# A change to a kernel

A Trainium2 kernel in Tile for eight cores. Each change is traced through the code before it is run; then its result is given, and at the end why.

## The inputs

From the reference program:

~~~python
D_MODEL = 1024
BATCH = 1
SEQ = 512
DEPTH = 2
GRID_W = 64
CTX_LEN = 256
HEAD_DIM = 64
BLOCK = 128
EPS = 1e-6
ROPE_THETA = 10000.0
NEG_INF = -1e30
A_HEADS = 4
A_KV_HEADS = 2
WINDOW = 128
B_HEADS = 4
B_Q_RANK = 192
B_KV_RANK = 128
B_NOPE = 64
B_ROPE = 32
B_V = 64
C_HEADS = 4
C_QK = 32
C_V = 64
D_HEADS = 4
D_KV_HEADS = 2
N_EXPERTS = 16
CAPACITY_FACTOR = 2
D_EXPERT = 1024
A_COLS = A_HEADS * HEAD_DIM + 2 * A_KV_HEADS * HEAD_DIM
B_COLS = B_Q_RANK + B_KV_RANK + B_ROPE
C_COLS = 4 * C_HEADS * C_QK + C_HEADS * C_V
D_COLS = D_HEADS * HEAD_DIM + 2 * D_KV_HEADS * HEAD_DIM
IN_COLS = A_COLS + B_COLS + C_COLS + D_COLS
COL_SPLITS = (A_COLS, A_COLS + B_COLS, A_COLS + B_COLS + C_COLS)
MIX_WIDTH = A_HEADS * HEAD_DIM + B_HEADS * B_V + C_HEADS * C_V + D_HEADS * HEAD_DIM
kernel_name = "hybrid_parallel_heads_diffusion_block"
_drawn_inputs = setup_float32
def setup_float32(seed: int = 0) -> dict:
    key = jax.random.key(0)
    ks = jax.random.split(key, 24)
    D, L = D_MODEL, DEPTH
    def nrm(i, shape, s):
        return jax.random.normal(ks[i], shape, jnp.float32) * s
    def gain(i, shape):
        return 1.0 + nrm(i, shape, 0.02)
    return {
        "x": nrm(0, (BATCH, SEQ, D), 1.0),
        "c": nrm(1, (BATCH, D), 1.0),
        "ctx": nrm(2, (BATCH, CTX_LEN, D), 1.0),
        "c_ctx": nrm(3, (D,), 1.0),
        "w_mod": nrm(4, (L, D, 6 * D), 0.5 * D ** -0.5),
        "b_mod": nrm(5, (L, 6 * D), 0.02),
        "g_attn": gain(6, (L, D)),
        "g_ffn": gain(7, (L, D)),
        "w_in": nrm(8, (L, D, IN_COLS), D ** -0.5),
        "a_sink": nrm(9, (L, A_HEADS), 0.5),
        "b_q_norm": gain(10, (L, B_Q_RANK)),
        "b_w_uq": nrm(11, (L, B_Q_RANK, B_HEADS * (B_NOPE + B_ROPE)), B_Q_RANK ** -0.5),
        "b_kv_norm": gain(12, (L, B_KV_RANK)),
        "b_w_ukv": nrm(13, (L, B_KV_RANK, B_HEADS * (B_NOPE + B_V)), B_KV_RANK ** -0.5),
        "c_lambda": nrm(14, (L, 4, C_QK), 0.1),
        "c_subln": gain(15, (L, C_V)),
        "d_q_norm": gain(16, (L, HEAD_DIM)),
        "d_k_norm": gain(17, (L, HEAD_DIM)),
        "w_out": nrm(18, (L, MIX_WIDTH, D), MIX_WIDTH ** -0.5),
        "w_router": nrm(19, (L, D, N_EXPERTS), D ** -0.5),
        "w_gate": nrm(20, (L, N_EXPERTS, D, D_EXPERT), D ** -0.5),
        "w_up": nrm(21, (L, N_EXPERTS, D, D_EXPERT), D ** -0.5),
        "w_down": nrm(22, (L, N_EXPERTS, D_EXPERT, D), D_EXPERT ** -0.5),
        "g_final": gain(23, (D,)),
    }
def setup_float32(seed=0):
    import zlib
    import numpy as np
    out = dict(_drawn_inputs(seed))
    spreads = {}
    factors = {'g_attn': 8.0,
     'g_ffn': 5.832,
     'a_sink': 8.0,
     'b_q_norm': 8.0,
     'b_w_uq': 2.691,
     'b_kv_norm': 8.0,
     'c_lambda': 2.997,
     'c_subln': 8.0,
     'd_q_norm': 8.0,
     'd_k_norm': 8.0,
     'g_final': 2.905}
    for name, (base, spread) in spreads.items():
        noise = np.random.default_rng([zlib.crc32(name.encode()), seed]).standard_normal(out[name].shape)
        drawn = base * np.exp(spread * noise) if base else spread * noise
        out[name] = __import__('jax').numpy.asarray(drawn.astype(out[name].dtype))
    for name, factor in factors.items():
        out[name] = (out[name] * factor).astype(out[name].dtype)
    return out
def setup_inputs():
    return {k: jnp.asarray(v).astype(jnp.bfloat16) for k, v in setup_float32(0).items()}
~~~

## The kernel

This version passes the check below. Parts that the changes do not touch are left out, as marked.

~~~python
import math
import ml_dtypes
import numpy as np
import concourse.bass as bass
from concourse import mybir
C8 = ("core_a", "core_b", "hbm")
G8 = [list(range(8))]
BF, F16, F32 = mybir.dt.bfloat16, mybir.dt.float16, mybir.dt.float32
ALU, ACTF, AX = mybir.AluOpType, mybir.ActivationFunctionType, mybir.AxisListType
P, D, T, NLAT, NCTX = 128, 1024, 96, 64, 32
EPS = 1e-6
DEPTH = 2
CHUNKS_COL = (0, 1, 3, 4)
NKB = 13
NVH = 12
VW = 129
def input_shard_spec():
    return {
        "x": (None, C8, None),
        "ctx": (None, C8, None),
        "c": (None, C8),
        "c_ctx": (C8,),
        "w_mod": (None, C8, None),
        "w_gate": (None, C8, None, None),
        "w_up": (None, C8, None, None),
        "w_down": (None, C8, None, None),
    }
# ... lines 28 to 43 left out
def window_masks():
    ms = np.zeros((8, P, 8, 16, 4), np.float32)
    for r in range(8):
        q = r * 64 + np.arange(64)
        k = np.arange(512)
        bad = np.abs(k[None, :] - q[:, None]) > 128
        m = np.where(bad, -1e30, 0.0)
        mk = m.reshape(64, 8, 4, 16).transpose(0, 1, 3, 2)
        ms[r, :64], ms[r, 64:] = mk, mk
    return ms.astype(ml_dtypes.bfloat16)
def kernel(tc, ins, outs):
    nc = tc.nc
    V, S, PE, PL, SY = nc.vector, nc.scalar, nc.tensor, nc.gpsimd, nc.sync
    def bc(ap, shape, *axes):
        for a in axes:
            ap = ap.unsqueeze(a)
        return ap.to_broadcast(shape)
# ... lines 61 to 70 left out
    sel_d = nc.inline_tensor(sel_np, name="sel")
    iota_np = np.tile(np.arange(64, dtype=np.float32)[None] - 1000.0, (P, 1))
    iota_d = nc.inline_tensor(iota_np, name="iotam")
    def pool(name, bufs=1, **kw):
        return tc.tile_pool(name=name, bufs=bufs, **kw)
    with pool("const") as cst, pool("wslot", 5) as wsl, pool("wfix") as wfx, pool("small", 2) as sm:
        psum = {}
        class Banks:
            def __init__(self, name, pairs, singles, proj=0):
                self.cm = pool(name, space=bass.MemoryType.PSUM)
                self.n = (pairs, singles, proj)
            def __enter__(self):
                psum["p"], psum["n"] = self.cm.__enter__(), self.n
            def __exit__(self, *a):
                self.cm.__exit__(*a)
        def big():
            return psum["p"].tile([P, 1024], F32, name="big", tag="big", bufs=psum["n"][0])
        def one(shape=None, dt=F32):
            return psum["p"].tile(shape or [P, 512], dt, name="one", tag="one", bufs=psum["n"][1])
        def pjt():
            return psum["p"].tile([P, 512], F32, name="pj", tag="pj", bufs=psum["n"][2])
        def gate(dst, ev):
            PL.tensor_copy(dst, ev)
        pid = SY.partition_id()
        ccb = cst.tile([P, 2], BF, name="ccb")
        SY.dma_start(out=ccb[:, 0:1], in_=ins["c"][:, :].rearrange("a p -> p a"))
        SY.dma_start(out=ccb[:, 1:2], in_=ins["c_ctx"][:].unsqueeze(1))
        wm = [wsl.tile([P, 8192], BF, name="wslot") for _ in range(2)]
        xin = wm[0][0:T, 6144:7168]
        SY.dma_start(out=xin[0:64, :], in_=ins["x"][0])
        SY.dma_start(out=xin[64:96, :], in_=ins["ctx"][0])
        SY.dma_start(out=wm[0][:, 0:2048], in_=ins["w_mod"][0, :, 0:2048])
        c16 = cst.tile([P, 3 * P], BF, name="c16")
        SY.dma_start(out=c16[:], in_=cst16_d[:, :])
        identb, trib, onesb = c16[:, 0:P], c16[:, P:2 * P], c16[:, 2 * P:3 * P]
        id32 = cst.tile([P, P], F32, name="id32")
        SY.dma_start(out=id32[:], in_=id32_d[:, :])
        rows = cst.tile([P, P], BF, name="rows")
        SY.dma_start(out=rows[0:16, :], in_=ins["g_attn"][:, :].rearrange("l (a b) -> (l a) b", b=P))
        SY.dma_start(out=rows[16:32, :], in_=ins["g_ffn"][:, :].rearrange("l (a b) -> (l a) b", b=P))
        SY.dma_start(out=rows[32:128, :], in_=ins["b_mod"][:, :].rearrange("l (a b) -> (l a) b", b=P))
        rows2 = cst.tile([8, P], BF, name="rows2")
        def win_src(l):
            return ins["w_in"][l].rearrange("(k p) c -> p k c", p=P)
        def load_bd(l):
            wbc = wfx.tile([P, 8, 1120], BF, name="wbc")
            return [wbc, None]
        def load_ad():
            return wsl.tile([P, 8, 1024], BF, name="wslot")
        def dma_b(w, l):
            SY.dma_start(out=w[0][:, :, 0:352], in_=win_src(l)[:, :, 512:864])
        def dma_d(w, l):
            SY.dma_start(out=w[1][:, :, 512:1024], in_=win_src(l)[:, :, 1632:2144])
        def dma_a(w, l):
            SY.dma_start(out=w[1][:, :, 0:512], in_=win_src(l)[:, :, 0:512])
        def dma_c(w, l):
            SY.dma_start(out=w[0][:, :, 352:864], in_=win_src(l)[:, :, 864:1376])
            SY.dma_start(out=w[0][:, :, 864:1120], in_=win_src(l)[:, :, 1376:1632])
        def load_b(l):
            uq = wfx.tile([P, 2, 384], BF, name="uq")
            SY.dma_start(out=uq[:, 0, :], in_=ins["b_w_uq"][l, 0:128])
            SY.dma_start(out=uq[0:64, 1, :], in_=ins["b_w_uq"][l, 128:192])
            ukv = wfx.tile([P, 512], BF, name="ukv")
            SY.dma_start(out=ukv[:], in_=ins["b_w_ukv"][l])
            return uq, ukv
        def load_wout(l, ev=None):
            w = wfx.tile([P, 8, D], BF, name="wout")
            s = ins["w_out"][l].rearrange("(k p) c -> p k c", p=P)
            if ev is not None:
                gate(w[:, 0:8:2, 0:1], bc(ev, [P, 4, 1], 1))
            for q in range(4):
                SY.dma_start(out=w[:, 2 * q:2 * q + 2, :], in_=s[:, 2 * q:2 * q + 2, :])
            return w
        def load_exp(l, i, ev=None):
            e, nm = divmod(i, 3)
            w = wsl.tile([P, 8, D], BF, name="wslot")
            s = ins[("w_gate", "w_up", "w_down")[nm]][l, e].rearrange("(k p) c -> p k c", p=P)
            if ev is not None:
                gate(w[:, 0:8:2, 0:1], bc(ev, [P, 4, 1], 1))
            for q in range(4):
                SY.dma_start(out=w[:, 2 * q:2 * q + 2, :], in_=s[:, 2 * q:2 * q + 2, :])
            return w
        rope = cst.tile([T, 96], F32, name="rope")
        SY.dma_start(out=rope[:], in_=rope_d[bass.ds(pid * T, T), :])
        bn_b = cst.tile([T, 2, 320], BF, name="bn_b")
        SY.dma_start(out=bn_b[:, :, 0:192], in_=ins["b_q_norm"][:, :].partition_broadcast(T))
        SY.dma_start(out=bn_b[:, :, 192:320], in_=ins["b_kv_norm"][:, :].partition_broadcast(T))
        win = load_bd(0)
        win[1] = load_ad()
        dma_b(win, 0)
        wb = load_b(0)
        dma_d(win, 0)
        dn_b = cst.tile([T, 2, 2, 64], BF, name="dn_b")
        SY.dma_start(out=dn_b[:, 0], in_=ins["d_q_norm"][:, :].partition_broadcast(T))
        SY.dma_start(out=dn_b[:, 1], in_=ins["d_k_norm"][:, :].partition_broadcast(T))
        cos64, sin64, cos32, sin32 = rope[:, 0:32], rope[:, 32:64], rope[:, 64:80], rope[:, 80:96]
        ones32 = cst.tile([P, P], F32, name="ones32")
        V.memset(ones32[:], 1.0)
        mhalf = cst.tile([P, 8], F32, name="mhalf")
        V.memset(mhalf[:], -0.5)
        NS = (64, 32)
        qA = [cst.tile([P, 2, 4, n], F16, name="qA%d" % n) for n in NS]
        qD = [cst.tile([P, 2, 4, n], F16, name="qD%d" % n) for n in NS]
        qB = [cst.tile([P, 2, 4, n], F16, name="qB%d" % n) for n in NS]
        qC = [cst.tile([P, 2, 4, 2, n], F16, name="qC%d" % n) for n in NS]
        qR = [cst.tile([T, 4, n], F16, name="qR%d" % n) for n in NS]
        for q in qC:
            PL.memset(q[:], 0.0)
        cols = cst.tile([P, P], F32, name="cols")
        mods = cst.tile([P, 2, 48, 2], F32, name="mods")
        xT = cst.tile([P, 8, T], F32, name="xT")
        cc4 = cst.tile([P, 4], BF, name="cc4")
        ident16 = cst.tile([P, P], F16, name="ident16")
        dn, sub = dn_b, cst.tile([T, 2, 64], F32, name="sub")
        neglam = cst.tile([T, 2], F32, name="neglam")
        wr = cst.tile([P, 2, 8, 16], F32, name="wr")
        wrm = cst.tile([P, 2, 8, 2, 16], F32, name="wrm")
        rbias = cst.tile([T, 2, 16], F32, name="rbias")
        snk = cst.tile([P, 2, 3], F32, name="snk")
        nsnk = cst.tile([P, 2, 3], F32, name="nsnk")
        maskS = cst.tile([P, 512], BF, name="maskS")
        iotam = cst.tile([P, 64], F32, name="iotam")
        cols2 = cst.tile([P, 8], F32, name="cols2")
        lam_init = [0.8 - 0.6 * math.exp(-0.3 * l) for l in range(2)]
        def mod_mm(dst, jobs):
            pt = one()
            for n, (w, c0) in enumerate(jobs):
                PE.matmul(pt[:, 4 * n:4 * n + 4], lhsT=w[:, c0:c0 + 128], rhs=cc4[:], start=True, stop=True)
            V.tensor_reduce(dst, pt[:, 0:4 * len(jobs)].rearrange("p (n h c) -> p n c h", h=2, c=2), AX.X, ALU.add)
        def gains(l, which):
            sc = mods[:, l, 8 + 24 * which:16 + 24 * which, :]
            g = cols[:, 16 * which + 8 * l:16 * which + 8 * l + 8]
            V.scalar_tensor_tensor(sc, sc, 1.0, bc(g, [P, 8, 2], 2), ALU.add, ALU.mult)
        def allgather_mod(dst, mine):
            with tc.collective(replica_groups=G8, shared_outs=[dst[:]], sems=1) as cc:
                inc = cc.remote_dma_broadcast_einops(dst[:], mine[:].rearrange("p a b -> p (a b)"), remote_sem=cc.sems[0], repeat="R p f -> S p R f")
                cc.wait_inc(cc.sems[0], inc, acquire=[dst[:]])
        def late_small(pj):
            rb = wm[1][:, 6144:6400].rearrange("p (l k e) -> p l k e", l=2, k=8)
            SY.dma_start(out=rb, in_=ins["w_router"][:, :, :].rearrange("l (k p) e -> p l k e", p=P))
            PL.tensor_copy(wr[:], rb)
            SY.dma_start(out=rows2[:], in_=ins["g_final"][:].rearrange("(a b) -> a b", b=P))
            SY.dma_start(out=maskS[:], in_=ms_d[bass.ds(pid * P, P), :])
            SY.dma_start(out=iotam[:], in_=iota_d[:, :])
            sub_b = wm[1][0:T, 6656:6784].rearrange("p (a b) -> p a b", a=2)
            lam_b = wm[1][0:T, 6400:6656].rearrange("p (a b c) -> p a b c", a=2, b=4)
            snk_b = wm[1][:, 6784:6792]
            SY.dma_start(out=snk_b, in_=ins["a_sink"][:, :].rearrange("a b -> (a b)").partition_broadcast(P))
            SY.dma_start(out=sub_b, in_=ins["c_subln"][:, :].partition_broadcast(T))
            SY.dma_start(out=lam_b, in_=ins["c_lambda"][:, :, :].partition_broadcast(T))
            lt = pj.tile([T, 2, 2, 32], F32, name="lt", tag="bd", bufs=2)
            lv = lam_b.rearrange("p l (a b) c -> p l a b c", b=2)
            PL.tensor_tensor(lt[:], lv[:, :, :, 0, :], lv[:, :, :, 1, :], ALU.mult)
            ls = cst.tile([T, 2, 2], F32, name="ls")
            V.tensor_reduce(ls[:], lt[:], AX.X, ALU.add)
            S.activation(ls[:], ls[:], ACTF.Exp)
            PL.tensor_tensor(neglam[:], ls[:, :, 1], ls[:, :, 0], ALU.subtract)
            for l in range(2):
                PL.tensor_scalar(neglam[:, l:l + 1], neglam[:, l:l + 1], -lam_init[l], 1.0, ALU.add, ALU.mult)
                PL.tensor_scalar(sub[:, l], sub_b[:, l], 1.0 - lam_init[l], 1.0, ALU.mult, ALU.mult)
            sv = snk_b.rearrange("p (l k j) -> p l k j", l=2, k=2)
            for j in range(2):
                PL.tensor_copy(snk[64 * j:64 * j + 64, :, 0:2], sv[64 * j:64 * j + 64, :, :, j])
            for kv in range(2):
                for j in range(2):
                    p0 = 64 * kv + 32 * j
                    PL.tensor_copy(snk[p0:p0 + 32, :, 2:3], sv[p0:p0 + 32, :, kv, j:j + 1])
            PL.tensor_scalar(nsnk[:], snk[:], -8.0, 1.0, ALU.mult, ALU.mult)
        def rsqrt_(t, v, scale, bias):
            u = sm.tile([t.shape[0], t.free_size()], F32, name="rsu%d" % t.free_size(), bufs=2)
            V.tensor_scalar(u[:], v, scale, bias, ALU.mult, ALU.add)
            PL.tensor_tensor(t, u[:], mhalf[0:t.shape[0], 0:t.free_size()], ALU.pow)
        rcn = cst.tile([T, 1], F32, name="rcn")
        class Norm:
            def __init__(self, w, actp, **kw):
                self.w = w
                self.sq = actp.tile([P, 8, T], F32, name="sq", **kw)
                self.pt = one()
            def chunk(self, d0, n):
                sq = self.sq[:, d0:d0 + n, 0:self.w]
                S.activation(sq, xT[:, d0:d0 + n, 0:self.w], ACTF.Square)
                if n == 2:
                    V.tensor_tensor(sq[:, 0], sq[:, 0], sq[:, 1], ALU.add)
                else:
                    V.tensor_tensor(sq[:, 0:2], sq[:, 0:2], sq[:, 2:4], ALU.add)
                    V.tensor_tensor(sq[:, 0], sq[:, 0], sq[:, 1], ALU.add)
                PE.matmul(self.pt[0:self.w, 0:1], lhsT=sq[:, 0], rhs=ones32[:, 0:1], start=(d0 == 0), stop=(d0 + n == 8))
            def done(self):
                rsqrt_(rcn[0:self.w], self.pt[0:self.w, 0:1], 1.0 / D, EPS)
        def residual(po, l, g0, d0, n, w, actp):
            pv_ = po[:, 0:128 * n].rearrange("p (n c) -> p n c", c=128)
            for sg in range(2 if w == T else 1):
                a, b = ((0, 64), (64, 96))[sg]
                tmp = actp.tile([P, n, b - a], F32, name="tmp%d" % sg, bufs=1)
                V.tensor_tensor(tmp[:], pv_[:, :, a:b], bc(mods[:, l, g0 + d0:g0 + d0 + n, sg], [P, n, b - a], 2), ALU.mult)
                (PL if sg else V).tensor_tensor(xT[:, d0:d0 + n, a:b], xT[:, d0:d0 + n, a:b], tmp[:], ALU.add)
        def split(hi, lo, src):
            S.copy(hi, src)
            V.tensor_tensor(lo, src, hi, ALU.subtract)
        scale = {"A": 0.125, "D": 0.125, "B": 96.0 ** -0.5, "C": 32.0 ** -0.5}
        KB = {"B": (0, 0), "D": (0, 5), "A": (1, 0), "C": (1, 2)}
        VB = {"B": (0, 0), "D": (0, 4), "A": (1, 0), "C": (1, 2)}
        NK = (7, 6)
        for l in range(DEPTH):
# ... lines 275 to 279 left out
            with pool("attn%d" % l) as at:
                hq = at.tile([P, 2, 8, T], F16, name="hq")
                hh, hl = hq[:, 0], hq[:, 1]
                xs = hq[0:T].rearrange("p a b c -> p (a b c)")[:, 0:D]
                lg = at.tile([T, 16], F32, name="lg")
                banks = Banks("psq%d" % l, 0, 4, 4)
                banks.__enter__()
                with pool("norm%d" % l) as nm_:
                    if l == 0:
                        ccs = nm_.tile([P, 2], F32, name="ccs")
                        S.activation(ccs[:], ccb[:], ACTF.Exp, scale=-1.0)
                        V.tensor_scalar(ccs[:], ccs[:], 1.0, None, ALU.add)
                        V.reciprocal(ccs[:], ccs[:])
                        V.tensor_tensor(ccs[:], ccs[:], ccb[:], ALU.mult)
                        V.tensor_copy(cc4[:, 0:2], ccs[:])
                        V.tensor_tensor(cc4[:, 2:4], ccs[:], cc4[:, 0:2], ALU.subtract)
                        mp0 = nm_.tile([P, 16, 2], F32, name="mp0")
                        ma0 = nm_.tile([P, 8, 32], F32, name="ma0")
                        mod_mm(mp0[:], [(wm[0], 128 * j) for j in range(16)])
                        allgather_mod(ma0, mp0)
                        pt = one([P, P], BF)
                        PE.transpose(pt[:], rows[:], identb)
                        V.tensor_copy(cols[:], pt[:])
                        PL.memset(rows[:], 0.0)
                        V.tensor_copy(ident16[:], identb)
                        pt = one([P, 8, T], BF)
                        for k in range(8):
                            PE.transpose(pt[:, k, :], xin[:, 128 * k:128 * k + 128], identb[0:T, 0:T])
                        V.tensor_copy(xT[:, 0:4], pt[:, 0:4])
                        S.copy(xT[:, 4:8], pt[:, 4:8])
                    if l == 0:
                        sqr = nm_.tile([T, D], F32, name="sqr")
                        rc0 = nm_.tile([T, 1], F32, name="rc0")
                        S.activation(sqr[:], xin, ACTF.Square, accum_out=rc0[:])
                        rsqrt_(rcn[:], rc0[:], 1.0 / D, EPS)
                    dgn = nm_.tile([T, T], F32, name="dgn")
# ... lines 316 to 332 left out
                    xg_ = nm_.tile([P, 8, T], F32, name="xg_")
                    h32 = nm_.tile([P, 8, T], F32, name="h32")
# ... lines 335 to 342 left out
                with pool("kv%d" % l) as kvt:
                    kT = [kvt.tile([P, NK[x], 8, T], F16, name="kT%d" % x) for x in range(2)]
                    vg = [kvt.tile([P, 6, 6 * VW], F16, name="vg%d" % x) for x in range(2)]
                    ksend1 = kvt.tile([P, NK[1], T], F16, name="ksend1")
                    vsend1 = kvt.tile([T, 6, VW], F16, name="vsend1")
                    with pool("proj%d" % l) as pj:
                        def proj(dst, wt, c0, n):
                            i = 0
                            for hx in (hh, hl):
                                for k in range(8):
                                    PE.matmul(dst, lhsT=hx[:, k, :], rhs=wt[:, k, c0:c0 + n], start=(i == 0), stop=(i == 15))
                                    i += 1
                        ksend = [pj.tile([P, NK[0], T], F16, name="ksend0"), ksend1]
                        vsend = [pj.tile([T, 6, VW], F16, name="vsend0"), vsend1]
# ... lines 357 to 359 left out
                        def vput(kind, src, n):
                            x, h0 = VB[kind]
                            S.copy(vsend[x][:, h0:h0 + n, 0:64], src)
                            V.tensor_tensor(vsend[x][:, h0:h0 + n, 65:129], src, vsend[x][:, h0:h0 + n, 0:64], ALU.subtract)
                        def do_rope(dst1, dst2, src, cos, sin, H, half):
                            t1 = pj.tile([T, 512], F32, name="rt1", tag="rt1", bufs=2)
                            t2 = pj.tile([T, 512], F32, name="rt2", tag="rt2", bufs=1)
                            a = t1[:, 0:H * 2 * half].rearrange("p (h s d) -> p h s d", h=H, s=2)
                            b = t2[:, 0:H * 2 * half].rearrange("p (h s d) -> p h s d", h=H, s=2)
                            V.tensor_tensor(a, src, bc(cos, [T, H, 2, half], 1, 1), ALU.mult)
                            V.tensor_tensor(b, src, bc(sin, [T, H, 2, half], 1, 1), ALU.mult)
                            PL.tensor_tensor(dst1, a[:, :, 0], b[:, :, 1], ALU.subtract)
                            PL.tensor_tensor(dst2, b[:, :, 0], a[:, :, 1], ALU.add)
                        def place(kind, qf, kf, qt, d):
                            nq, nk = qf.shape[1], kf.shape[1]
                            x, kb = KB[kind]
                            krow = pj.tile([T, nk, 2, d], F16, name="krow%d" % (nk * d), bufs=2 if nk == 2 else 1)
                            S.copy(krow[:, :, 0], kf)
                            V.tensor_tensor(krow[:, :, 1], kf, krow[:, :, 0], ALU.subtract)
                            qrow = pj.tile([T, 2, nq, 2, d], F16, name="qrow", tag="qrow", bufs=2)
                            qd = bc(qf, [T, nq, 2, d], 2)
                            S.copy(qrow[:, 0], qd)
                            V.tensor_tensor(qrow[:, 1], qd, qrow[:, 0], ALU.subtract)
                            nb = nk * 2 * d // 128
                            kr_ = krow[:].rearrange("p a b c -> p (a b c)")
                            qr_ = qrow[:].rearrange("p s a b c -> p (s a b c)")
                            pk = one([P, nb, T], F16)
                            for i in range(nb):
                                PE.transpose(pk[:, i], kr_[:, 128 * i:128 * i + 128], ident16[0:T, 0:T])
                            S.copy(ksend[x][:, kb:kb + nb].rearrange("p a (i t) -> p a t i", t=6), pk[:].rearrange("p a (t i) -> p a t i", t=6))
                            pq = one([P, 2, 4, T], F16)
                            for i in range(8):
                                PE.transpose(pq[:, i // 4, i % 4], qr_[:, 128 * i:128 * i + 128], ident16[0:T, 0:T])
                            for sg in range(ns):
                                a, b = ((0, 64), (64, 96))[sg]
                                eng = (S.copy, V.tensor_copy)[sg] if not last else V.tensor_copy
                                if kind == "C":
                                    for ab in range(2):
                                        r = slice(64 * ab, 64 * ab + 64)
                                        eng = V.tensor_copy if ab else S.copy
                                        for hl_ in range(2):
                                            eng(qt[sg][r, hl_, :, ab, :], pq[r, hl_, :, a:b])
                                else:
                                    eng(qt[sg][:], pq[:, :, :, a:b])
                        def exchange(x):
                            with tc.collective(replica_groups=G8, shared_outs=[kT[x][:], vg[x][:]], sems=2) as cc:
                                i1 = cc.remote_dma_broadcast_einops(kT[x][:], ksend[x][:], remote_sem=cc.sems[0], repeat="R p a c -> S p a R c")
                                i2 = cc.remote_dma_broadcast_einops(vg[x][:], vsend[x][:].rearrange("p h d -> p (h d)"), remote_sem=cc.sems[1],
                                                                    repeat="R (t i) c -> S (R i) t c", sizes={"t": 6, "i": 16})
                                cc.wait_inc(cc.sems[0], i1, acquire=[kT[x][:]])
                                cc.wait_inc(cc.sems[1], i2, acquire=[vg[x][:]])
                        pB = pjt()
                        proj(pB[0:T, 0:352], wbc, 0, 352)
                        junk = pj.tile([T, 384], F32, name="junk", tag="bd", bufs=2)
                        bl = pj.tile([T, 384], F32, name="bl", tag="bd", bufs=2)
                        bs = pj.tile([T, 2], F32, name="bs")
# ... lines 416 to 420 left out
                        lr = pj.tile([T, 2, 320], F16, name="lr")
# ... lines 422 to 426 left out
                        lT = pj.tile([P, 2, 3, T], F16, name="lT")
                        S.copy(lT[:, :, 0::2], pt[:, :, 0::2, 0:T])
                        V.tensor_copy(lT[0:64, :, 1], pt[0:64, :, 1, 0:T])
                        kr = pj.tile([T, 32], F32, name="kr")
# ... lines 431 to 443 left out
                        qr = pj.tile([T, 4, 2, 16], F32, name="qr")
                        do_rope(qr[:, :, 0], qr[:, :, 1], pqv[:, :, 64:96].rearrange("p h (s d) -> p h s d", s=2), cos32, sin32, 4, 16)
                        place("B", pqv[:, :, 0:64], pkvv[:, :, 0], qB, 64)
                        rst = pj.tile([T, 5, 3, 32], F16, name="rst")
# ... lines 448 to 463 left out
                        dsq = pj.tile([T, 6, 64], F32, name="dsq", tag="bd", bufs=2)
                        pDv = pD[0:T, 0:384].rearrange("p (h d) -> p h d", d=64)
                        S.activation(dsq[:], pDv, ACTF.Square)
                        ds_ = pj.tile([T, 6], F32, name="ds_")
                        V.tensor_reduce(ds_[:], dsq[:], AX.X, ALU.add)
                        rsqrt_(ds_[:], ds_[:], 1.0 / 64, EPS)
                        dnr = pj.tile([T, 6, 64], F32, name="dnr", tag="bd", bufs=2)
                        V.tensor_tensor(dnr[:], pDv, bc(ds_[:], [T, 6, 64], 2), ALU.mult)
                        PL.tensor_tensor(dnr[:, 0:4], dnr[:, 0:4], bc(dn[:, 0, l, :], [T, 4, 64], 1), ALU.mult)
                        PL.tensor_tensor(dnr[:, 4:6], dnr[:, 4:6], bc(dn[:, 1, l, :], [T, 2, 64], 1), ALU.mult)
                        vput("D", pD[0:T, 384:512].rearrange("p (h d) -> p h d", d=64), 2)
                        def qk64(kind, src, qt):
                            ro = pj.tile([T, 6, 2, 32], F32, name="ro", tag="rrow", bufs=1)
                            do_rope(ro[:, :, 0], ro[:, :, 1], src, cos64, sin64, 6, 32)
                            rv_ = ro[:].rearrange("p h s d -> p h (s d)")
                            place(kind, rv_[:, 0:4], rv_[:, 4:6], qt, 64)
                        qk64("D", dnr[:].rearrange("p h (s d) -> p h s d", s=2), qD)
                        exchange(0)
                        pA = pjt()
# ... lines 483 to 489 left out
                        if l == 0:
                            mp1 = at.tile([P, 80, 2], F32, name="mp1")
                            mod_mm(mp1[:], [(wm[0], 128 * j) for j in range(16, 48)] + [(wm[1], 128 * j) for j in range(48)])
                        rc = pj.tile([T, 16, 2, 16], F32, name="rc", tag="rrow", bufs=1)
# ... lines 494 to 498 left out
                        if l == 0:
                            late_small(pj)
                    banks.__exit__(None, None, None)
                    with pool("sdp%d" % l) as ap_, Banks("psa%d" % l, 2, 4):
                        om = ap_.tile([T, D], F32, name="om")
                        oc = ap_.tile([T, 4, 2, 64], F32, name="oc")
                        if l == 0:
                            ma1 = ap_.tile([P, 8, 160], F32, name="ma1")
                            allgather_mod(ma1, mp1)
# ... lines 508 to 515 left out
                        def flat(ap):
                            return ap.rearrange("p b c -> p (b c)")
                        def scores(kind, g, lat):
# ... lines 519 to 548 left out
                            nm = ap_.tile([P, 1], F32, name="nm", bufs=3)
# ... lines 550 to 552 left out
                            if kind == "A":
                                V.tensor_tensor(nm[:], nm[:], nsnk[:, l, sidx:sidx + 1], ALU.min)
                                se = ap_.tile([P, 1], F32, name="se", bufs=4)
                                S.activation(se[:], nm[:], ACTF.Exp, bias=snk[:, l, sidx:sidx + 1], scale=scale[kind])
                            nms = ap_.tile([P, 1], F32, name="nms", bufs=3)
                            V.tensor_scalar(nms[:], nm[:], scale[kind], None, ALU.mult)
                            n = parts[-1][1]
                            pr = ap_.tile([P, 768], F16, name="pr", bufs=2)
                            rd = ap_.tile([P, 1], F32, name="rd", bufs=4)
# ... lines 562 to 566 left out
                        def probs(kind, g, lat, x, vh, pr, rd):
                            pT = ap_.tile([P, 6, P], F16, name="pT", bufs=2)
                            pt = one([P, 6, P], F16)
                            c0 = 512 if lat else 0
                            cols_ = ([pr[:, t:512:4] for t in range(4)] if lat else []) + [pr[:, c0 + t:c0 + 256:2] for t in range(2)]
                            for i, c in enumerate(cols_):
                                PE.transpose(pt[:, i], c, ident16[:])
                            if lat:
                                S.copy(pT[:, 0:3], pt[:, 0:3])
                                V.tensor_copy(pT[:, 3:6], pt[:, 3:6])
                            else:
                                V.tensor_copy(pT[:, 0:2], pt[:, 0:2])
                            return pT
                        def values(kind, g, lat, x, vh, pr, rd, pT):
                            nkt = range(6) if lat else range(4, 6)
                            nv = len(vh)
                            pov = one()[:, 0:nv * 64].rearrange("p (h d) -> p h d", d=64)
                            for ti, t in enumerate(nkt):
                                for part, c0 in enumerate((0, 65)):
                                    PE.matmul(pov, lhsT=pT[:, ti, :], rhs=vgv[x][:, t, vh[0]:vh[0] + nv, c0:c0 + 64], start=(ti == 0 and part == 0), stop=(ti == len(nkt) - 1 and part == 1))
                            ncombo = 2 if lat else 4
                            rw = 64 if lat else 32
                            for c in range(ncombo):
                                if lat:
                                    vb = c if kind == "B" else 0
                                else:
                                    vb = c if kind == "B" else c // 2
                                hidx = (2 * g + c) if lat else ((4 * g + c) if kind == "C" else c)
                                p0 = rw * c
                                d0 = slice(0, 64) if lat else slice(64, 96)
                                if kind == "C":
                                    dst = oc[d0, hidx // 2, hidx % 2, :]
                                else:
                                    m0 = {"A": 0, "B": 256, "D": 768}[kind] + 64 * hidx
                                    dst = om[d0, m0:m0 + 64]
                                if c % 2:
                                    V.tensor_scalar(dst, pov[p0:p0 + rw, vb], rd[p0:p0 + rw], None, ALU.mult)
                                else:
                                    S.activation(dst, pov[p0:p0 + rw, vb], ACTF.Copy, scale=rd[p0:p0 + rw])
                        def differ():
                            cd = ap_.tile([T, 4, 64], F32, name="cd", tag="cd", bufs=2)
                            V.scalar_tensor_tensor(cd[0:w], oc[0:w, :, 1], neglam[0:w, l:l + 1], oc[0:w, :, 0], ALU.mult, ALU.add)
                            cq = ap_.tile([T, 4, 64], F32, name="cq", tag="cd", bufs=2)
                            S.activation(cq[0:w], cd[0:w], ACTF.Square)
                            cs = ap_.tile([T, 4], F32, name="cs")
                            V.tensor_reduce(cs[0:w], cq[0:w], AX.X, ALU.add)
                            rsqrt_(cs[0:w], cs[0:w], 1.0 / 64, EPS)
                            V.tensor_tensor(cd[0:w], cd[0:w], bc(sub[0:w, l, :], [w, 4, 64], 1), ALU.mult)
                            V.tensor_tensor(om[0:w, 512:768].rearrange("p (h d) -> p h d", d=64), cd[0:w], bc(cs[0:w], [w, 4, 64], 2), ALU.mult)
                        mh = ap_.tile([P, 8, T], F16, name="mh")
                        ml = ap_.tile([P, 8, T], F16, name="ml")
                        def collect(c0):
                            pt = one([P, 2, P], F32)
                            for i in range(2):
                                PE.transpose(pt[:, i, 0:w], om[0:w, 128 * (c0 + i):128 * (c0 + i) + 128], id32[0:w, 0:w])
                            split(mh[:, c0:c0 + 2, 0:w], ml[:, c0:c0 + 2, 0:w], pt[:, :, 0:w])
                        def outp(po, dcc, ks, fin):
                            for k in ks:
                                for mx in (mh, ml):
                                    PE.matmul(po[:, 128 * dcc:128 * dcc + w], lhsT=wo[:, k, 128 * dcc:128 * dcc + 128], rhs=mx[:, k, 0:w], start=False,
                                              stop=(fin and k == ks[-1] and mx is ml), skip_group_check=True)
                        units = []
                        for kind, nl, nc_ in (("B", 2, 1), ("D", 2, 1), ("C", 4, 2), ("A", 2, 1)):
                            units += [(kind, g, True) for g in range(nl)]
                            if not last:
                                units += [(kind, g, False) for g in range(nc_)]
# ... lines 633 to 638 left out
                        def rest_of_modulation():
                            sel = ap_.tile([2, T], F32, name="sel")
                            SY.dma_start(out=sel[:], in_=sel_d[:, :])
                            rb2 = ap_.tile([2, 32], F32, name="rb2")
                            V.tensor_reduce(mods[:, 0, 16:48, :].rearrange("p a b -> p (a b)"), ma1[:, :, 0:64].rearrange("p r f -> p f r"), AX.X, ALU.add)
                            V.tensor_reduce(mods[:, 1].rearrange("p a b -> p (a b)"), ma1[:, :, 64:160].rearrange("p r f -> p f r"), AX.X, ALU.add)
                            PL.tensor_tensor(mods[:, 0, 16:48, :], mods[:, 0, 16:48, :], bc(cols[:, 48:80], [P, 32, 2], 2), ALU.add)
                            PL.tensor_tensor(mods[:, 1], mods[:, 1], bc(cols[:, 80:128], [P, 48, 2], 2), ALU.add)
                            gains(0, 1)
                            gains(1, 0)
                            gains(1, 1)
                            pt = one()
                            for ll in range(2):
                                for sg in range(2):
                                    PL.tensor_tensor(wrm[:, ll, :, sg], wr[:, ll], bc(mods[:, ll, 32:40, sg], [P, 8, 16], 2), ALU.mult)
                                for k in range(8):
                                    PE.matmul(pt[0:2, 16 * ll:16 * ll + 16], lhsT=mods[:, ll, 24 + k, 0:2], rhs=wr[:, ll, k, :], start=(k == 0), stop=(k == 7))
                            V.tensor_copy(rb2[:], pt[0:2, 0:32])
                            pt = one()
                            PE.matmul(pt[0:T, 0:32], lhsT=sel[:], rhs=rb2[:], start=True, stop=True)
                            V.tensor_copy(rbias[:], pt[0:T, 0:32].rearrange("p (l e) -> p l e", l=2))
                        A_, B_ = {}, {}
                        nu = len(real)
                        for i in range(nu + 2):
# ... lines 663 to 666 left out
                            if i >= 2:
                                values(*A_[i - 2], B_[i - 2])
                                if l == 0 and i == 9:
                                    rest_of_modulation()
# ... lines 671 to 676 left out
                                if i - 2 == nu - 1:
                                    ahead = [j for j in due if tail[j] in "BD"]
                                    for j in ahead:
                                        due.remove(j)
                                        collect({"B": 2, "D": 6}[tail[j]])
                                    po = big()
                                    for z in range(2):
                                        PE.matmul(po[:, 512 * z:512 * z + 512], lhsT=rows[:], rhs=bc(identb, [P, 4, P], 1), start=True, stop=False, skip_group_check=True)
# ... lines 685 to 707 left out
                with pool("ffn%d" % l) as ff, Banks("psf%d" % l, 2, 4):
                    KEY = ((0, 4, 64),) if last else ((0, 4, 64), (4, 6, 32))
                    oneh = [ff.tile([P, b - a, 2, n], F16, name="oneh%d" % n) for a, b, n in KEY]
                    sgat = [ff.tile([P, b - a, 2, n], F16, name="sgat%d" % n) for a, b, n in KEY]
                    rm = ff.tile([T, 1], F32, name="rm")
                    V.tensor_reduce(rm[0:w], lg[0:w], AX.X, ALU.max, negate=True)
                    af = ff.tile([T, 16], F32, name="af")
                    rsum = ff.tile([T, 1], F32, name="rsum")
# ... lines 716 to 718 left out
                    ag = ff.tile([P, nt, 2], F32, name="ag")
                    with tc.collective(replica_groups=G8, shared_outs=[ag[:]], sems=1) as cc:
                        inc = cc.remote_dma_broadcast_einops(ag[:], af[0:w], remote_sem=cc.sems[0], rearrange="R (t i) (S e) -> S (R i) t e", sizes={"t": nt, "i": 16, "e": 2})
                        cc.wait_inc(cc.sems[0], inc, acquire=[ag[:]])
                    xg = ff.tile([P, nt, D], F16, name="xg", tag="xgsc")
                    with tc.collective(replica_groups=G8, shared_outs=[xg[:]], sems=1) as cc:
                        inc = cc.remote_dma_broadcast_einops(xg[:], xs[0:w], remote_sem=cc.sems[0], repeat="R (t i) c -> S (R i) t c", sizes={"t": nt, "i": 16})
                        cc.wait_inc(cc.sems[0], inc, acquire=[xg[:]])
                    if not last:
                        ev = ag[:, 0, 0:1]
# ... lines 729 to 736 left out
                    rank = ff.tile([P, nt, 2], F32, name="rank")
                    rj = ff.tile([P, 512], F32, name="rj")
                    rk = ff.tile([P, 512], F32, name="rk")
                    nag = ff.tile([P, nt], F32, name="nag")
# ... lines 741 to 751 left out
                    msk = ff.tile([P, nt, 2], BF, name="msk")
# ... lines 753 to 763 left out
                    slot = ff.tile([P, nt, 2], F32, name="slot")
                    V.scalar_tensor_tensor(slot[:], msk[:], -1000.0, pcv, ALU.mult, ALU.add)
                    sg4 = ff.tile([P, nt, 2], F32, name="sg4")
# ... lines 767 to 771 left out
                    xe = ff.tile([P, 8, 2, T], F16, name="xe")
# ... lines 773 to 788 left out
                    ys = [ff.tile([2 * n, D], F16, name="ys%d" % n) for _, _, n in KEY]
                    hids = []
                    for e in range(2):
                        wg, wu = wexp[3 * e:3 * e + 2]
                        hid = ff.tile([P, 8, T], F16, name="hid", bufs=2)
                        hids.append(hid)
                        for z in range(2):
# ... lines 796 to 803 left out
                            sg = ff.tile([P, 4, T], F32, name="sg", bufs=2)
# ... lines 805 to 807 left out
                        if e == 0:
                            sgT = []
                            for j, (a, b, n) in enumerate(KEY):
                                sT_ = ff.tile([2 * n, b - a, P], F16, name="sgT%d" % n)
# ... lines 812 to 821 left out
                    sc_ = ff.tile([P, nt, D], F16, name="sc_", tag="xgsc")
                    rv = [ff.tile([w, 8, 512], F16, name="rv%d" % h) for h in range(2)]
                    for h in range(2):
# ... lines 825 to 837 left out
                        with tc.collective(replica_groups=G8, shared_outs=[rv[h][:]], sems=1) as cc:
                            inc = cc.remote_dma_broadcast_einops(rv[h][:], sc_[:, :, hc], remote_sem=cc.sems[0], rearrange="R (S i) t c -> S (t i) R c")
                            cc.wait_inc(cc.sems[0], inc, acquire=[rv[h][:]])
                    nrm = Norm(w, ff)
                    for h in range(2):
# ... lines 843 to 852 left out
        with pool("fin") as fn, Banks("psz", 1, 2):
# ... lines 854 to 856 left out
            xn = fn.tile([P, 8, NLAT], F32, name="xn")
# ... lines 858 to 861 left out
            fo = fn.tile([NLAT, D], BF, name="fo")
            S.activation(fo[:, 0:512], pt[0:64, 0:512], ACTF.Copy, scale=rcn[0:64])
            V.tensor_scalar(fo[:, 512:1024], pt[0:64, 512:1024], rcn[0:64], None, ALU.mult)
            fa = fn.tile([NLAT, 8, D], BF, name="fa")
            with tc.collective(replica_groups=G8, shared_outs=[fa[:]], sems=1) as cc:
                inc = cc.remote_dma_broadcast_einops(fa[:], fo[:], remote_sem=cc.sems[0], repeat="R p c -> S p R c")
                cc.wait_inc(cc.sems[0], inc, acquire=[fa[:]])
            SY.dma_start(out=outs[0][0].rearrange("(r p) c -> p r c", r=8), in_=fa[:])
~~~

## The check

Each version is built for the chip and then run in the instruction-level simulator with its race detector on. The run must end, and the outputs must be finite and agree with the reference within bounds. A version can fail by a data race, a semaphore race, a deadlock, NaN or inf, wrong values, a read of memory that it has not written, or a refusal by the build. The simulator fills memory that was never written with NaN and refuses most reads of bytes that still belong to an earlier tile. Tile gives a tile its slot at its first write; tiles of one tag take their slots in the order in which the code first writes them, while other ready work may be reordered; a deadlock over slots is found when the kernel is built. The race detector takes semaphore waits and drains, with what follows from them, as order. Queue order serves between TensorE's matmuls and transposes, except in the row-tile case below; on another engine it does not order a compute instruction's write after an earlier compute instruction's read, whatever the distance. It also counts as data races, when nothing orders them, two engines on one PSUM bank and 32-partition quadrant, reads included; two matmuls from different row tiles of one tiling mode into one bank and quadrant; and two Pool instructions in which different Q7 cores both read or both write the same 16 partitions, the cores being counted from each operand's start partition. A wait on an engine's compute instruction covers its earlier compute instructions. Most reads of SBUF or PSUM bytes last written under another tensor's name are refused, padding included.

## Change 1, to the kernel above

~~~diff
--- before.py
+++ after.py
@@ -157,6 +157,10 @@
         SY.dma_start(out=bn_b[:, :, 192:320], in_=ins["b_kv_norm"][:, :].partition_broadcast(T))
         win = load_bd(0)
         win[1] = load_ad()
+        scratch = wsl.tile([P, 4096], F32, name="wslot")
+        ma1 = scratch[:, 0:1280].rearrange("p (r f) -> p r f", r=8)
+        mp1 = scratch[:, 1280:1440].rearrange("p (a b) -> p a b", b=2)
+        sel, rb2 = scratch[0:2, 1536:1536 + T], scratch[0:2, 1664:1696]
         dma_b(win, 0)
         wb = load_b(0)
         dma_d(win, 0)
@@ -202,9 +206,9 @@
             g = cols[:, 16 * which + 8 * l:16 * which + 8 * l + 8]
             V.scalar_tensor_tensor(sc, sc, 1.0, bc(g, [P, 8, 2], 2), ALU.add, ALU.mult)
         def allgather_mod(dst, mine):
-            with tc.collective(replica_groups=G8, shared_outs=[dst[:]], sems=1) as cc:
-                inc = cc.remote_dma_broadcast_einops(dst[:], mine[:].rearrange("p a b -> p (a b)"), remote_sem=cc.sems[0], repeat="R p f -> S p R f")
-                cc.wait_inc(cc.sems[0], inc, acquire=[dst[:]])
+            with tc.collective(replica_groups=G8, shared_outs=[dst], sems=1) as cc:
+                inc = cc.remote_dma_broadcast_einops(dst, mine.rearrange("p a b -> p (a b)"), remote_sem=cc.sems[0], repeat="R p f -> S p R f")
+                cc.wait_inc(cc.sems[0], inc, acquire=[dst])
         def late_small(pj):
             rb = wm[1][:, 6144:6400].rearrange("p (l k e) -> p l k e", l=2, k=8)
             SY.dma_start(out=rb, in_=ins["w_router"][:, :, :].rearrange("l (k p) e -> p l k e", p=P))
@@ -296,7 +300,7 @@
                         mp0 = nm_.tile([P, 16, 2], F32, name="mp0")
                         ma0 = nm_.tile([P, 8, 32], F32, name="ma0")
                         mod_mm(mp0[:], [(wm[0], 128 * j) for j in range(16)])
-                        allgather_mod(ma0, mp0)
+                        allgather_mod(ma0[:], mp0[:])
                         pt = one([P, P], BF)
                         PE.transpose(pt[:], rows[:], identb)
                         V.tensor_copy(cols[:], pt[:])
@@ -478,7 +482,12 @@
                             rv_ = ro[:].rearrange("p h s d -> p h (s d)")
                             place(kind, rv_[:, 0:4], rv_[:, 4:6], qt, 64)
                         qk64("D", dnr[:].rearrange("p h (s d) -> p h s d", s=2), qD)
+                        if l == 0:
+                            mod_mm(mp1, [(wm[0], 128 * j) for j in range(16, 48)] + [(wm[1], 128 * j) for j in range(48)])
+                            allgather_mod(ma1, mp1)
                         exchange(0)
+                        if l == 0:
+                            late_small(pj)
                         pA = pjt()
                         proj(pA[0:T, :], wad, 0, 512)
                         vput("A", pA[0:T, 384:512].rearrange("p (h d) -> p h d", d=64), 2)
@@ -487,9 +496,6 @@
                         proj(pC[0:T, :], wbc, 352, 512)
                         pCv = pjt()
                         proj(pCv[0:T, 0:256], wbc, 864, 256)
-                        if l == 0:
-                            mp1 = at.tile([P, 80, 2], F32, name="mp1")
-                            mod_mm(mp1[:], [(wm[0], 128 * j) for j in range(16, 48)] + [(wm[1], 128 * j) for j in range(48)])
                         rc = pj.tile([T, 16, 2, 16], F32, name="rc", tag="rrow", bufs=1)
                         do_rope(rc[:, :, 0], rc[:, :, 1], pC[0:T, :].rearrange("p (h s d) -> p h s d", h=16, s=2), cos32, sin32, 16, 16)
                         vput("C", pCv[0:T, 0:256].rearrange("p (h d) -> p h d", d=64), 4)
@@ -497,14 +503,28 @@
                         place("C", rcv[:, 0:8], rcv[:, 8:16], qC, 32)
                         exchange(1)
                         if l == 0:
-                            late_small(pj)
+                            SY.dma_start(out=sel, in_=sel_d[:, :])
+                            V.tensor_reduce(mods[:, 0, 16:48, :].rearrange("p a b -> p (a b)"), ma1[:, :, 0:64].rearrange("p r f -> p f r"), AX.X, ALU.add)
+                            V.tensor_reduce(mods[:, 1].rearrange("p a b -> p (a b)"), ma1[:, :, 64:160].rearrange("p r f -> p f r"), AX.X, ALU.add)
+                            PL.tensor_tensor(mods[:, 0, 16:48, :], mods[:, 0, 16:48, :], bc(cols[:, 48:80], [P, 32, 2], 2), ALU.add)
+                            PL.tensor_tensor(mods[:, 1], mods[:, 1], bc(cols[:, 80:128], [P, 48, 2], 2), ALU.add)
+                            gains(0, 1)
+                            gains(1, 0)
+                            gains(1, 1)
+                            pt = one()
+                            for ll in range(2):
+                                for sg in range(2):
+                                    PL.tensor_tensor(wrm[:, ll, :, sg], wr[:, ll], bc(mods[:, ll, 32:40, sg], [P, 8, 16], 2), ALU.mult)
+                                for k in range(8):
+                                    PE.matmul(pt[0:2, 16 * ll:16 * ll + 16], lhsT=mods[:, ll, 24 + k, 0:2], rhs=wr[:, ll, k, :], start=(k == 0), stop=(k == 7))
+                            V.tensor_copy(rb2, pt[0:2, 0:32])
+                            pt = one()
+                            PE.matmul(pt[0:T, 0:32], lhsT=sel, rhs=rb2, start=True, stop=True)
+                            V.tensor_copy(rbias[:], pt[0:T, 0:32].rearrange("p (l e) -> p l e", l=2))
                     banks.__exit__(None, None, None)
-                    with pool("sdp%d" % l) as ap_, Banks("psa%d" % l, 2, 4):
+                    with pool("sdp%d" % l) as ap_, Banks("psa%d" % l, 3, 2):
                         om = ap_.tile([T, D], F32, name="om")
                         oc = ap_.tile([T, 4, 2, 64], F32, name="oc")
-                        if l == 0:
-                            ma1 = ap_.tile([P, 8, 160], F32, name="ma1")
-                            allgather_mod(ma1, mp1)
                         ev = kT[1][:, 5, 7, 0:1]
                         if l == 0:
                             wo = load_wout(0, ev)
@@ -616,7 +636,7 @@
                         mh = ap_.tile([P, 8, T], F16, name="mh")
                         ml = ap_.tile([P, 8, T], F16, name="ml")
                         def collect(c0):
-                            pt = one([P, 2, P], F32)
+                            pt = one([P, 2, P], F32) if c0 in (2, 6) else big()[:, 0:256].rearrange("p (a b) -> p a b", a=2)
                             for i in range(2):
                                 PE.transpose(pt[:, i, 0:w], om[0:w, 128 * (c0 + i):128 * (c0 + i) + 128], id32[0:w, 0:w])
                             split(mh[:, c0:c0 + 2, 0:w], ml[:, c0:c0 + 2, 0:w], pt[:, :, 0:w])
@@ -636,27 +656,6 @@
                         for i, u in enumerate(units):
                             if isinstance(u, str):
                                 tail[real.index(units[i - 1])] = u
-                        def rest_of_modulation():
-                            sel = ap_.tile([2, T], F32, name="sel")
-                            SY.dma_start(out=sel[:], in_=sel_d[:, :])
-                            rb2 = ap_.tile([2, 32], F32, name="rb2")
-                            V.tensor_reduce(mods[:, 0, 16:48, :].rearrange("p a b -> p (a b)"), ma1[:, :, 0:64].rearrange("p r f -> p f r"), AX.X, ALU.add)
-                            V.tensor_reduce(mods[:, 1].rearrange("p a b -> p (a b)"), ma1[:, :, 64:160].rearrange("p r f -> p f r"), AX.X, ALU.add)
-                            PL.tensor_tensor(mods[:, 0, 16:48, :], mods[:, 0, 16:48, :], bc(cols[:, 48:80], [P, 32, 2], 2), ALU.add)
-                            PL.tensor_tensor(mods[:, 1], mods[:, 1], bc(cols[:, 80:128], [P, 48, 2], 2), ALU.add)
-                            gains(0, 1)
-                            gains(1, 0)
-                            gains(1, 1)
-                            pt = one()
-                            for ll in range(2):
-                                for sg in range(2):
-                                    PL.tensor_tensor(wrm[:, ll, :, sg], wr[:, ll], bc(mods[:, ll, 32:40, sg], [P, 8, 16], 2), ALU.mult)
-                                for k in range(8):
-                                    PE.matmul(pt[0:2, 16 * ll:16 * ll + 16], lhsT=mods[:, ll, 24 + k, 0:2], rhs=wr[:, ll, k, :], start=(k == 0), stop=(k == 7))
-                            V.tensor_copy(rb2[:], pt[0:2, 0:32])
-                            pt = one()
-                            PE.matmul(pt[0:T, 0:32], lhsT=sel[:], rhs=rb2[:], start=True, stop=True)
-                            V.tensor_copy(rbias[:], pt[0:T, 0:32].rearrange("p (l e) -> p l e", l=2))
                         A_, B_ = {}, {}
                         nu = len(real)
                         for i in range(nu + 2):
@@ -666,8 +665,6 @@
                                 B_[i - 1] = probs(*A_[i - 1])
                             if i >= 2:
                                 values(*A_[i - 2], B_[i - 2])
-                                if l == 0 and i == 9:
-                                    rest_of_modulation()
                                 if tail.get(i - 3) == "C":
                                     differ()
                                 if i - 2 == nu - 1:
~~~

### Trace

1. The diff, hunk by hunk.
- A new `scratch` tile takes tag `wslot`: [P,4096] F32, 16 KiB per partition. Its views are `ma1` (columns 0:1280), `mp1` (1280:1440), `sel` (rows 0:2, 1536:1632) and `rb2` (rows 0:2, 1664:1696).
- `allgather_mod` takes access patterns instead of tiles. The `ma0`/`mp0` call adds `[:]`.
- `mod_mm(mp1, ...)` and `allgather_mod(ma1, mp1)` move to before `exchange(0)`; `late_small(pj)` moves to just after it.
- The old `mp1` in `at` goes away.
- The body of `rest_of_modulation` moves to after `exchange(1)`, on `psq` tag `one`.
- `Banks("psa")` goes from (2,4) to (3,2). The old `ma1` goes away.
- `collect` uses `big()` for `c0` 0 and 4. The old function and its call at `i == 9` go away.

2. View shapes. 8*160 = 1280, so `ma1` is [P,8,160]. 1440-1280 = 160 = 80*2, so `mp1` is [P,80,2]. `mod_mm` has 32+48 = 80 jobs and 320 fp32 PSUM columns, inside one bank's 512. Its reduce gives [P,80,2], which matches. `sel` is [2,96] and `rb2` is [2,32], and no two views overlap. `mine.rearrange("p a b -> p (a b)")` gives f = 160, the last dimension of `ma1`. All views step partitions through dim 0 only.

3. Slots of `wslot`: five of 16 KiB. The users up to here are `wm[0]`, `wm[1]`, `win[1]`, then `scratch`. Does `scratch` fit? [P,4096] F32 is 16384 bytes, equal to [P,8192] BF, so the pool does not grow. Its first write is the V reduce in `mod_mm`.
If left-out lines took the other two slots earlier, `scratch` would wait for a slot, perhaps that of `wm[0]`. The last weight read of `wm[0]` is in matmuls that write PSUM and do not need `scratch`, so no cycle closes through that tile. Later expert loads wait for `wm`, `win[1]` and `scratch`, whose last uses all lie before the `sdp` pool and depend on no expert. Closed.

4. Are the weights in place when `mod_mm` moves up? The `w_mod` loads beyond `wm[0][:, 0:2048]` are left out. Between the new and old places of `mod_mm`, the diff prints old lines 481-484 and 487-489. Only 485-486 remain, and they must at least define `pC` and feed `qA`. A weight load there is improbable but unseen. The columns read end at 47*128+128 = 6144, so `xin` at 6144:7168 is not touched.

5. `late_small` earlier. It writes `wm[1]` at 6144 to 6792; the matmuls read `wm[1]` below 6144, so no bytes meet. `lt` takes tag `bd`, bufs 2: the users in order are `junk`, `bl`, `dsq`, `dnr`, `lt`. `lt` gets the slot of `dsq`, which `V.tensor_reduce(ds_[:], dsq[:], ...)` has finished with. `lt` is [T,128] F32 against 384, so it fits. `wr` is written here, before `wrm` and the router matmuls read it. Closed.

6. Pool instructions with shifted starts. `late_small` holds copies starting at partitions 32, 64 and 96. Does the move set them beside a new conflicting Pool instruction? Their operands are `snk` and `snk_b`; the new neighbours, among them the ropes of A and the later modulation, start at partition 0 and touch other bytes, which settles shared bytes alone. `nsnk` reads `snk` as before, a dependence Tile waits on. The order among the copies is as in the passing version. No new pairing on shared bytes is found; whether different Q7 cores meet on the same 16 partitions is not settled by that.

7. The gather into `scratch`. The peers write `ma1`; `mp1` is the send source; `cc.wait_inc(..., acquire=[dst])` names the same view. Could `sel`, `rb2` or `mp1` collide with the incoming writes? Columns 1280 and up are disjoint from 0:1280. The readers are the two V reduces on `ma1[:, :, 0:64]` and `ma1[:, :, 64:160]`, which come after the acquire in the program. All cores trace the same order (mod, x=0, x=1), so no core waits on a collective that another has placed later. These three collectives each have their own `cc.sems`. A sliced destination is a new form for this helper; no printed line refuses it.

8. The moved modulation body. `mods[:, 0, 16:48]` and `mods[:, 1]` are fully written by the reduces before the Pool adds. `cols` was filled at the start of layer 0. `gains` reads `cols` 0:32. `sel` is written by DMA and `rb2` by V from `pt[0:2, 0:32]`, both under the name `scratch`, before the matmul with K = 2. Both matmul operands start at partition 0 and are F32 in SBUF. The two `ll` groups share a bank, but each finishes before the next starts; the Trainium skill's PSUM page says the first-matmul flag clears bits and not data, so columns 0:16 survive. The block ends before `banks.__exit__`.

9. Banks. `psq` has 4+4 = 8. `psa` has 3*2+2 = 8. Inside the loop, `probs` and `values` each take a `one` and are evacuated to SBUF by S or V, so two slots rotate without a cycle. At the last unit, `collect` for 2 and 6 may use `one`, then `po` holds one `big`, leaving two for later `collect` calls on 0 and 4.
Could three `one` tiles be held together in the left-out lines 685-707? A norm accumulator and a logits accumulator would make two, and moving the late `collect` calls to `big` leaves those two room. The number held there cannot be counted from the print.

10. The `big` form of `collect`: 256 fp32 columns lie in the first bank of the pair. The transposes write `pt[:, i, 0:w]` from F32 `om`, and `split` reads only `0:w`, all of it written. Rows 0 to 127 come from 128 columns of `om`. No unwritten byte is read.

11. Reuse of `scratch` by an expert. Its first write waits for every accessor, among them the send of `mp1`, the reduces, the matmul reading `sel` and `rb2`. `ksend0` in `pj` already relies on a send being such an accessor, and nothing differs in kind here.

12. Weighing. No printed line yields a fault. The riskiest new access is the peers' write into the view `ma1` of a tile that also holds the send source; the disjoint columns 0:1280 and 1280:1440, with `acquire=[dst]`, close it. What remains is a slot deadlock over the two `one` banks in unprinted lines, possible but not shown. The forecast is a pass.

Verdict before the run: it passes the check (chance of passing: 75 in 100).

### Result

The version passed the check.

## Why change 1 passed

A near version read memory that it had not written, or went out of bounds:

~~~text
concourse.bass_interp.WorkerFailure: Worker process crashed during simulation: 1 (exit code 1), 2 (exit code 1), 3 (exit code 1), 5 (exit code 1), 6 (exit code 1)
Worker 1 raised RuntimeError: Attempt to read data for sbuf tensor wr_166 (id: 40) accessed memory that's uninitialized
(The other workers' errors are in this exception's `raised`, and on stderr.)
~~~

From that version to this one:

~~~diff
--- before.py
+++ after.py
@@ -487,4 +487,6 @@
                             allgather_mod(ma1, mp1)
                         exchange(0)
+                        if l == 0:
+                            late_small(pj)
                         pA = pjt()
                         proj(pA[0:T, :], wad, 0, 512)
@@ -520,6 +522,4 @@
                             PE.matmul(pt[0:T, 0:32], lhsT=sel, rhs=rb2, start=True, stop=True)
                             V.tensor_copy(rbias[:], pt[0:T, 0:32].rearrange("p (l e) -> p l e", l=2))
-                        if l == 0:
-                            late_small(pj)
                     banks.__exit__(None, None, None)
                     with pool("sdp%d" % l) as ap_, Banks("psa%d" % l, 3, 2):
~~~

The place that the near version breaks is `wr`. Its only printed writer is `PL.tensor_copy(wr[:], rb)` in `late_small`. The change moves its readers, the `wrm` multiplies and the matmuls with `rhs=wr[:, ll, k, :]`, out of the attention loop to just after `exchange(1)`. What keeps this right is the `late_small(pj)` call placed after `exchange(0)`, ahead of those readers in the code.

The near version differs only in that call: it stood after the modulation block. The readers were then traced before any write of `wr` existed, so Tile had no write for them to depend on, and worker 1 stopped with `Attempt to read data for sbuf tensor wr_166`, uninitialized. The message names the tensor, not the instruction; likely a `wrm` multiply or a router matmul.

The deciding rule comes from the code and the message: a write traced after a read cannot supply it. In the kernel before the change the old `late_small(pj)` preceded the `sdp` pool, and `rest_of_modulation` ran at `i == 9`, so the order held there.

The `scratch` views hold too: `ma1` is acquired before its reduces, and `sel` and `rb2` are written before the matmul reads them.

On a chip. No chip run of this version is shown, and a pass in the simulator leaves that open.

The trace in hindsight. The forecast was right. Step 5 decided it, in the sentence that `wr` is written before `wrm` and the router matmuls read it; step 12 ranked the gather into `scratch` as riskier, while the near version failed on `wr`. Recounted: 8*160 = 1280, 80 jobs, 320 columns, 16384 bytes, and 8 banks in each pool all hold. Step 4 on weight loads, step 9 on the `one` tiles held at once, and step 3 on slots taken earlier rested on left-out lines; the pass settles these for the simulator. It also settles step 7's doubt about a sliced destination. Step 11 leaned on `ksend0` as precedent, not a rule.

To carry over. When a block of readers is moved earlier in a Tile kernel, list every tensor it reads and check that each one's writing call, helpers included, is still traced before it.
